# A change to a kernel

A Trainium2 kernel in raw Bass. Each change is traced through the code before it is run; then its result is given, and at the end why.

## The inputs

From the reference program:

~~~python
D_MODEL = 1024
BATCH = 1
SEQ = 128
DEPTH = 1
DEC_BATCH = 1
DEC_SEQ = 256
PAST_LEN = 128
GRID_W = 64
D_MIX = D_MODEL
D_RNN = D_MIX // 2
D_FOURIER = D_MIX - D_RNN
RNN_HEADS = 8
RNN_HEAD_DIM = D_RNN // RNN_HEADS
CONV_W = 4
CONV_LEFT = 2
RG_C = 8.0
FOURIER_GROUPS = 4
FOURIER_GROUP_DIM = D_FOURIER // FOURIER_GROUPS
D_IN = 2 * D_RNN + D_FOURIER
N_GROUPS = 4
EXPERTS_PER_GROUP = 4
N_EXPERTS = N_GROUPS * EXPERTS_PER_GROUP
TOP_K = 2
D_EXPERT = D_MODEL // 2
ALPHA = (2.0 * DEPTH) ** 0.25
BETA = (8.0 * DEPTH) ** -0.25
LN_EPS = 1e-5
N_MOD = 6
kernel_name = "hybrid_rglru_fnet_hmoe_flow_step"
~~~

The reference program's inputs, by name, type and shape:

~~~text
x_prompt: float32 [1, 128, 1024]
x_sample: float32 [1, 256, 1024]
state_rglru: float32 [1, 1, 2, 512]
c: float32 [1, 1024]
c_ctx: float32 [1024]
ln_in_g: float32 [1024]
ln_in_b: float32 [1024]
w_ada: float32 [1, 1024, 6144]
b_ada: float32 [1, 6144]
w_in: float32 [1, 1024, 1536]
conv_w: float32 [1, 4, 512]
conv_b: float32 [1, 512]
rg_wa: float32 [1, 2, 8, 64, 64]
rg_ba: float32 [1, 2, 512]
rg_wi: float32 [1, 2, 8, 64, 64]
rg_bi: float32 [1, 2, 512]
rg_lam: float32 [1, 2, 512]
fn_w: float32 [1, 4, 128, 128]
fn_b: float32 [1, 512]
w_out: float32 [1, 1024, 1024]
ln1_g: float32 [1, 1024]
ln1_b: float32 [1, 1024]
router_g_w: float32 [1, 1024, 4]
router_g_b: float32 [1, 4]
router_e_w: float32 [1, 1024, 16]
router_e_b: float32 [1, 16]
ex_w_gate: float32 [1, 16, 1024, 512]
ex_w_up: float32 [1, 16, 1024, 512]
ex_w_down: float32 [1, 16, 512, 1024]
ln2_g: float32 [1, 1024]
ln2_b: float32 [1, 1024]
~~~

## The kernel

This version passes the check below. Parts that the changes do not touch are left out, as marked.

~~~python
from contextlib import ExitStack
import numpy as np
import concourse.bass as bass
from concourse import mybir
F32 = mybir.dt.float32
F32R = mybir.dt.float32r
BF16 = mybir.dt.bfloat16
I32 = mybir.dt.int32
ALU = mybir.AluOpType
ACT = mybir.ActivationFunctionType
AX = mybir.AxisListType
P = 128
D = 1024
KD = D // P
SEQ = 128
LAT = 256
TOK = SEQ + LAT
NT = TOK // P
# ... lines 19 to 21 left out
NE = 16
# ... lines 23 to 37 left out
NP1 = 17
HALF = P // 2
# ... lines 40 to 46 stand in the diff
G2_AT = NE - 3
WROW_AT = 4
C_ID = 0
C_COD16 = 128
C_COD4 = C_COD16 + 16
C_SUM = C_COD4 + 4
# ... lines 53 to 59 stand in the diff
NDFT = F_TRI + 2 * P
A_C, A_CTX, A_BADA, A_LNG, A_LNB, A_CW, A_CB, A_L1G, A_L1B, NA = 0, 8, 16, 64, 72, 80, 96, 100, 108, 116
B_BA, B_BI, B_LAM, B_ST, B_FB, NB = 0, 8, 16, 24, 32, 36
SH1, SC1, G1, SH2, SC2, G2 = range(6)
def constants():
    c = np.zeros((P, NCONST), np.float32)
    c[:, C_ID:C_ID + P] = np.eye(P)
    c[:, C_IOTA:C_IOTA + NSLOT] = np.arange(NSLOT)
    c[:, C_COD16:C_COD16 + NE] = NE - np.arange(NE)
    c[:, C_COD4:C_COD4 + NG] = NG - np.arange(NG)
    c[:, C_ROW] = np.arange(P) % HALF
# ... lines 71 to 76 stand in the diff
        c[q::32, C_LG + q] = 1
    def dft(n):
        a = 2 * np.pi * (np.outer(np.arange(n), np.arange(n)) % n) / n
        return np.cos(a) / np.sqrt(n), np.sin(a) / np.sqrt(n)
# ... lines 81 to 94 left out
def build(nc, t):
    ctx = ExitStack()
    with ctx:
        def sem(name):
            return ctx.enter_context(nc.semaphore(name))
        def at(name, off, shape, dt=F32):
            return nc.alloc_sbuf_tensor_at(name, shape, dt, offset=off)
# ... lines 102 to 105 left out
        xn = at("xn", o, [P, NT, D])
        o += NT * D * 4
        place = [o]
        def keep(name, shape, dt=F32):
            n = int(np.prod(shape[1:])) * (2 if dt == BF16 else 4)
            n = (n + 31) // 32 * 32
            place[0] += n
            return at(name, place[0] - n, shape, dt)
        cst = keep("cst", [P, NCONST])
# ... lines 115 to 120 stand in the diff
        cond = keep("cond", [P, KD, 2])
        cond32 = keep("cond32", [P, KD, 38])
        cmod = keep("cmod", [P, 2, KD, 2])
        bga = keep("bga", [P, 16])
        spl = keep("spl", [P, 6, 8])
        stat = keep("stat", [P, NT, 16])
        stin = keep("stin", [P, 16])
        small = keep("small", [P, 8])
        pw = keep("pw", [P, 2, NT])
# ... lines 130 to 140 left out
        rt = keep("rt", [P, 8, NT, NE])
        rs = keep("rs", [P, 12, NT])
        seltmp = at("seltmp", router0, [P, TOK])
        A0 = place[0]
# ... lines 145 to 160 stand in the diff
        xs = [at("xs0", A0 + 26624, [P, KD, CAP]), at("xs1", A0 + 30720, [P, KD, CAP])]
        sg = at("sg", A0 + 34816, [P, FE])
        hid = at("hid", A0 + 36864, [P, FE])
        hTs = at("hTs", A0 + 38912, [P, KF, CAP])
# ... lines 165 to 185 left out
        fnw = at("fnw", o, [P, FG, P]); o += FG * P * 4
        hfb = at("hfb", o, [P, 2, W]); o += 2 * W * 4
# ... lines 188 to 194 stand in the diff
        o += max(3 * 4 * W * 4, 2 * D * 4)
        xc = at("xc", o, [P, CR, W]); o += CR * W * 4
        xpad = at("xpad", o, [P, CR, XW + 1])
        fold = at("fold", o, [P, FG, TOK]); o += CR * (XW + 1) * 4
# ... lines 199 to 205 left out
        PS = ctx.enter_context(nc.psum_tensor("PS", [P, 8, 512], F32))
        s = {n: sem(n) for n in (
# ... lines 208 to 218 stand in the diff
            "g2_ps g2_sb fin_done wrow_ps wrow_sb wsum_a wsum_b p_ps z_done "
# ... lines 220 to 225 stand in the diff
        def need(eng, name, value):
            if isinstance(value, int) and value <= 0:
                return
            eng.wait_ge(s[name], value)
# ... lines 230 to 247 left out
        ADA_GROUPS = [(0,), (1,), (2, 3), (4, 5), (6, 7, 8, 9), (10, 11)]
# ... lines 249 to 269 left out
        def tokens_of(eng, e):
            return eng.value_load(cnt[0:1, 1 + e:2 + e], min_val=0, max_val=TOK)
# ... lines 272 to 293 left out
        def _(sp):
            for i in range(NT):
                tokens = t["x_prompt"][0] if i == 0 else t["x_sample"][0, (i - 1) * P:i * P]
                sp.dma_start(xn[:, i, :], tokens).then_inc(x_in[i], 16)
                if i > 0:
                    sp.dma_start(pos[:, i - 1, :], t["pos"][(i - 1) * P:i * P]).then_inc(pos_in[i - 1], 16)
            for u, (src, c0) in enumerate(p1_units):
                if u >= RING:
                    sp.wait_ge(s["p1_used"], used_before.get(u, u + 1 - RING))
# ... lines 303 to 332 left out
            for i in range(NT):
                sp.wait_ge(s["fin_done"], i + 1)
                dst = t["y_prompt"][0] if i == 0 else t["y_sample"][0, (i - 1) * P:i * P]
# ... lines 336 to 338 left out
        def _(act):
# ... lines 340 to 344 left out
            def link(ins):
                n_step[0] += 1
                ins.then_inc(s["act_step"], 1)
                act.wait_ge(s["act_step"], n_step[0])
# ... lines 349 to 359 left out
            def ada_rows(g):
                act.wait_ge(s["p1_used"], ADA_COUNT[ADA_GROUPS[g][-1]])
                need(act, "modT_ps", g)
                act.copy(mrow[:, :], PS[:, ADA_BANK[g], :]).then_inc(s["mrow_sb"], 1)
# ... lines 364 to 400 left out
            for w in range(12):
                if w in GATE_WITHIN:
                    gate(GATE_WITHIN[w])
                if w % 4 == 3:
                    act.wait_ge(s["p1_used"], 5 + w // 4)
# ... lines 406 to 409 left out
                if w < 4:
                    act.copy(xpad[:, c, 2:2 + W], src).then_inc(s["win_sb"], 1)
                elif w < 8:
                    act.copy(xf[:, c, :], src).then_inc(s["win_sb"], 1)
                else:
                    act.copy(gr[:, c, :], src).then_inc(s["win_sb"], 1)
# ... lines 416 to 419 left out
                if w == 8:
                    act.wait_ge(s["maps_ps"], 1)
                    act.copy(maps[:, :, :], PS[:, 6:8, :]).then_inc(s["maps_sb"], 1)
            def z_copy(g):
                act.wait_ge(s["z_ps"], g + 1)
                if g >= 2:
                    act.wait_ge(s["f_ps"], g - 1)
                act.copy(Z[:, g % 2, :], PS[:, 6 + g % 2, 0:TOK]).then_inc(s["z_sb"], 1)
# ... lines 428 to 430 left out
            for r, n in enumerate(("ln_in_g", "ln_in_b")):
# ... lines 432 to 437 stand in the diff
            ada_rows(4)
            act.wait_ge(s["yr_done"], CR)
            act.wait_ge(s["row_ps"], 1)
            act.wait_ge(s["modT_ps"], 5)
            act.copy(mrow[0:KD, 0:2 * P], PS[0:KD, 6, 0:2 * P]).then_inc(s["row_sb"], 1)
            act.wait_ge(s["row_sb"], 1)
# ... lines 444 to 448 left out
            act.wait_ge(s["row_ps"], 2)
            act.copy(mrow[0:KD, :], PS[0:KD, 6, :]).then_inc(s["row_sb"], 1)
            act.wait_ge(s["row_sb"], 2)
            act.dma_start(t["row_scratch"][2:6].rearrange("r (k n) -> k r n", n=P),
                          mrow[0:KD, :].rearrange("k (r n) -> k r n", n=P)).then_inc(s["mod2_out"], 16)
            act.wait_ge(s["yf_sb"], FG)
# ... lines 455 to 459 left out
            for k, n in enumerate(("ln1_g", "ln1_b")):
                act.dma_start(rows[:, 6 + k, :], t[n].partition_broadcast(P)).then_inc(s["ln1_in"], 16)
            root(NT)
            def h2_copies(i):
# ... lines 464 to 489 stand in the diff
            act.activation(rt[:, 6, :, 0:NG], rt[:, 5, :, 0:NG], ACT.Exp).then_inc(s["pos_pool"], 1)
            act.activation(rs[:, 5, :], rs[:, 4, :], ACT.Exp).then_inc(s["pos_pool"], 1)
            counts = {}
            def x_in(e):
# ... lines 494 to 505 stand in the diff
                    act.copy(dst[:, 0:KD // 2, 0:HALF], xTa[:, :, bass.ds(off, HALF)])
                    act.copy(dst[:, KD // 2:, 0:HALF], xTb[:, :, bass.ds(off, HALF)]).then_inc(s["xs_ready"], 1)
                def many():
# ... lines 509 to 531 stand in the diff
                fork(act, counts[e],
                     lambda: act.activation(sg[:, 0:FE // 2], PS[:, 0, 0:FE // 2], ACT.Tanh, scale=0.5)
                     .then_inc(s["sg_done"], 1),
                     lambda: act.activation(sg[:, :], PS[:, 0, :], ACT.Tanh, scale=0.5).then_inc(s["sg_done"], 1))
            def hid_out(e):
# ... lines 537 to 539 left out
                fork(act, counts[e],
                     lambda: act.copy(hTs[:, 0:2, :], PS[:, 2, 0:2 * P].rearrange("p (c n) -> p c n", n=P))
                     .then_inc(s["hts_done"], 1),
                     lambda: act.copy(hTs[:, :, :], PS[:, 2, :].rearrange("p (c n) -> p c n", n=P))
                     .then_inc(s["hts_done"], 1))
            def y_out(e):
                used(act, unit(e, 2))
# ... lines 547 to 554 stand in the diff
                if e < LAST - 1:
                    fork(act, counts[e],
                         lambda: act.copy(dst[:, 0:512], PS[:, 3, :]).then_inc(s["yh_done"], 1),
                         lambda: act.copy(dst[:, :], both).then_inc(s["yh_done"], 1))
                    return
                act.wait_ge(s["wsum_b"], e - LAST + 2)
                w = wl[:, e % 2:e % 2 + 1]
# ... lines 562 to 569 stand in the diff
                act.wait_ge(s["g2_ps"], n + 1)
                act.copy(g2r[:, n // 2, (n % 2) * 512:(n % 2 + 1) * 512], PS[:, 7, :]).then_inc(s["g2_sb"], 1)
            for e in range(NE):
# ... lines 573 to 576 left out
                if e in (WROW_AT, WROW_AT + 1):
                    act.wait_ge(s["wrow_ps"], e - WROW_AT + 1)
                    act.copy(wrow[:, e - WROW_AT, :], PS[:, 7, 0:TOK]).then_inc(s["wrow_sb"], 1)
# ... lines 580 to 590 left out
            def again(k, pb, e):
# ... lines 592 to 594 left out
                act.copy(xs[0][:, KD // 2:, :], xTb[:, :, bass.ds(off, CAP)]).then_inc(s["ov_xs"], 1)
# ... lines 596 to 598 left out
                act.copy(hTs[:, :, :], PS[:, 2, :].rearrange("p (c n) -> p c n", n=P)).then_inc(s["ov_hts"], 1)
                act.wait_ge(s["ov_y"], k + 1)
                act.copy(yh[:, :], PS[:, 3:5, :].rearrange("p a n -> p (a n)")).then_inc(s["ov_yh"], 1)
            def moments(i):
                act.wait_ge(s["z_done"], i + 1)
                need(act, "mom_sq", i)
                act.activation(gsum[:, :], y12[:, i, :], ACT.Copy, accum_out=stat[:, i, 0:1]).then_inc(s["mom_sum"], 1)
                act.wait_ge(s["mom_sum"], i + 1)
                act.activation(stat[:, i, 1:2], stat[:, i, 0:1], ACT.Copy, scale=-1.0 / D).then_inc(s["mom_mean"], 1)
# ... lines 608 to 622 left out
        def _(dve):
# ... lines 624 to 628 left out
            def link(ins):
                step(ins)
                dve.wait_ge(s["dve_step"], n_step[0])
# ... lines 632 to 640 left out
            def token_var(i):
                dve.wait_ge(x_in[i], 16)
# ... lines 643 to 683 left out
            def mod_out(n):
                c0 = ADA[n][0] * KD + 4 * ADA[n][1]
                g = GROUP_OF[n]
                b0, size, m = ada_base(g), len(ADA_GROUPS[g]), n - ADA_GROUPS[g][0]
                dve.wait_ge(s["modT_ps"], max(g + 1, 2))
                dve.tensor_tensor(modT[:, c0:c0 + 4, :],
                                  PS[:, 7, b0:b0 + 8 * size].rearrange("p (n g s) -> p n g s", g=size, s=2)[:, :, m, :],
                                  cols[:, A_BADA + c0:A_BADA + c0 + 4].unsqueeze(2).broadcast_to([P, 4, 2]),
                                  ALU.add).then_inc(s["mod_sb"], 1)
            def modulate(hf):
# ... lines 694 to 706 left out
                for k in range(k0, k0 + 4):
                    for q, (c0, n) in enumerate(SEG):
                        last = dve.tensor_scalar(hT[:, k, c0:c0 + n], hT[:, k, c0:c0 + n], cmod[:, 0, k, q:q + 1],
# ... lines 710 to 728 left out
            def folds():
# ... lines 730 to 741 left out
                dve.nop().then_inc(s["fold_done"], 1)
# ... lines 743 to 748 left out
            def fourier_out(g):
                dve.wait_ge(s["f_ps"], g + 1)
                dve.tensor_scalar(yfs[:, g, :], PS[:, g, 0:TOK], cols[:, NA + B_FB + g:NA + B_FB + g + 1], None,
                                  ALU.add).then_inc(s["yf_sb"], 1)
            for b in range(2):
# ... lines 754 to 769 left out
                for it in range(4 * b, 4 * b + 4):
# ... lines 771 to 783 left out
                    dve.tensor_copy(stin[:, 4 * d + c:4 * d + c + 1], hfb[:, d, edge:edge + 1]).then_inc(s["state_done"], 1)
# ... lines 785 to 788 left out
                    dve.wait_ge(s["state_done"], it + 1)
                    if b:
                        fourier_out(it - 4)
            dve.wait_ge(s["p1_used"], 7)
            dve.wait_ge(s["gelu_th"], 1)
            for c in range(CR):
# ... lines 795 to 800 left out
                dve.nop().then_inc(s["yr_done"], 1)
# ... lines 802 to 807 stand in the diff
            sc2 = modT[:, SC2 * KD:SC2 * KD + KD, :]
            sh2 = modT[:, SH2 * KD:SH2 * KD + KD, :]
            g1col = cols[:, A_L1G:A_L1G + KD].unsqueeze(2).broadcast_to([P, KD, 2])
# ... lines 811 to 814 left out
            dve.tensor_tensor(sc2, sc2, g1col, ALU.mult).then_inc(s["mod2_done"], 1)
            dve.wait_ge(s["lnin_in"], 32)
            for i in range(NT):
                link(dve.tensor_tensor(xn[:, i, :], xn[:, i, :], lnin[:, 0, :], ALU.mult))
# ... lines 819 to 828 stand in the diff
                if i < NT - 1:
                    dve.wait_ge(s["mix_ps"], i + 1)
                    link(dve.tensor_tensor(m, mixed, rows[:, 1 if i else 0, :], ALU.mult))
                    link(dve.scalar_tensor_tensor(out=x, in0=x, scalar=ALPHA, in1=m, op0=ALU.mult, op1=ALU.add))
                    norm_var(x, stat[:, i, :])
                else:
                    for h in range(2):
                        to = slice(512 * h, 512 * (h + 1))
                        dve.wait_ge(s["p1_used"], 14 + h)
# ... lines 838 to 848 left out
                step(dve.scalar_tensor_tensor(out=m, in0=x, scalar=stat[:, i, 12:13], in1=rows[:, 2 + q, :],
                                              op0=ALU.subtract, op1=ALU.mult))
# ... lines 851 to 860 stand in the diff
                                   rb[:, :].unsqueeze(1).broadcast_to([P, NT, 20]), ALU.add))
# ... lines 862 to 864 left out
            def first_max(x, n, code, oh, mx, tmp):
                link(dve.tensor_reduce(mx, x, AX.X, ALU.max))
                link(dve.tensor_tensor(tmp, x, wide(mx, n), ALU.is_equal))
                cd = cst[:, code:code + n].unsqueeze(1).broadcast_to([P, NT, n])
# ... lines 869 to 876 stand in the diff
            marks = og.unsqueeze(3).broadcast_to([P, NT, NG, EPG])
# ... lines 878 to 887 left out
            dve.tensor_tensor(rs[:, 4, :], rs[:, 2, :], rs[:, 1, :], ALU.subtract).then_inc(s["assign_done"], 1)
# ... lines 889 to 895 stand in the diff
            step(dve.tensor_tensor(rt[:, 4], place_ps, oh2, ALU.mult))
            step(dve.tensor_copy(totoff[:, :, :], PS[:, 1, NT * NE:(NT + 2) * NE].rearrange("p (a e) -> p a e", e=NE)))
            dve.wait_ge(s["dve_step"], n_step[0] - 1)
            step(dve.tensor_reduce(pw[:, 0, :], rt[:, 3], AX.X, ALU.add))
# ... lines 900 to 928 stand in the diff
            step(dve.tensor_copy(cnt[:, 1:1 + NE], tot))
            for pb in range(PASSES):
                step(dve.tensor_scalar(cnt[:, 1 + NE + pb * NE:1 + NE + (pb + 1) * NE], off, float(pb * CAP),
# ... lines 932 to 937 stand in the diff
                link(dve.scalar_tensor_tensor(out=io[:, q, :], in0=tot, scalar=row, in1=io[:, q, :], op0=ALU.is_gt,
                                              op1=ALU.mult))
                dve.tensor_scalar(io[:, q, :], io[:, q, :], -1.0, None, ALU.add).then_inc(s["io_done"], 1)
# ... lines 941 to 948 left out
            dve.tensor_tensor(comb[:, :, :], rt[:, 3], rt[:, 4], ALU.add).then_inc(s["comb_done"], 1)
            counts = {}
# ... lines 951 to 968 left out
                                                      op0=ALU.mult, op1=ALU.mult).then_inc(s["hid_done"], 1))
            def choose(e):
                if e == 0:
# ... lines 972 to 978 stand in the diff
                    dve.wait_ge(s["wrow_sb"], 2)
# ... lines 980 to 987 left out
                def rows_of(q):
# ... lines 989 to 993 left out
                    dve.scalar_tensor_tensor(out=selT[e % 2][:, :], in0=Prow[:, 1, :], scalar=io[:, q, e:e + 1],
                                             in1=seltmp[:, :], op0=ALU.is_equal, op1=ALU.add).then_inc(s["selT_done"], 1)
                fork(dve, counts[e], lambda: rows_of(0), lambda: rows_of(1))
            def y_low(e):
# ... lines 998 to 1000 left out
                if e >= LAST - 1:
                    w = wl[:, e % 2:e % 2 + 1]
                    fork(dve, counts[e],
                         lambda: dve.scalar_tensor_tensor(out=low[:, 0:512], in0=PS[:, yb, :], scalar=w,
                                                          in1=high[:, 0:512].bitcast(F32), op0=ALU.mult,
                                                          op1=ALU.subtract).then_inc(s["yl_done"], 1),
                         lambda: dve.scalar_tensor_tensor(out=low[:, :], in0=PS[:, yb:yb + 2, :].rearrange("p a n -> p (a n)"),
                                                          scalar=w, in1=high[:, :].bitcast(F32), op0=ALU.mult,
                                                          op1=ALU.subtract).then_inc(s["yl_done"], 1))
                    return
                fork(dve, counts[e],
                     lambda: dve.tensor_tensor(low[:, 0:512], PS[:, 3, :], high[:, 0:512].bitcast(F32), ALU.subtract)
                     .then_inc(s["yl_done"], 1),
                     lambda: dve.tensor_tensor(low[:, :], PS[:, 3:5, :].rearrange("p a n -> p (a n)"),
                                               high[:, :].bitcast(F32), ALU.subtract).then_inc(s["yl_done"], 1))
# ... lines 1016 to 1051 left out
            def again(k, pb, e):
# ... lines 1053 to 1062 left out
                dve.scalar_tensor_tensor(out=selT[0][:, :], in0=Prow[:, 1, :], scalar=row,
                                         in1=seltmp[:, :], op0=ALU.is_equal, op1=ALU.add).then_inc(s["ov_sel"], 1)
                dve.wait_ge(s["ov_yh"], k + 1)
                dve.tensor_tensor(yl[:, :], PS[:, 3:5, :].rearrange("p a n -> p (a n)"),
                                  yh[:, :].bitcast(F32), ALU.subtract).then_inc(s["ov_yl"], 1)
# ... lines 1068 to 1086 left out
            def variance(i):
                st = stat[:, i, :]
                dve.wait_ge(s["mom_sq"], i + 1)
                dve.tensor_scalar(st[:, 13:14], st[:, 2:3], 1.0 / D, LN_EPS, ALU.mult, ALU.add).then_inc(s["var_done"], 1)
# ... lines 1091 to 1118 left out
        def _(pool):
            n_step = [0]
            def link(ins):
                n_step[0] += 1
                ins.then_inc(s["pool_step"], 1)
                pool.wait_ge(s["pool_step"], n_step[0])
# ... lines 1125 to 1139 left out
            pool.memset(wr[:, :, NG + NE:], 0.0).then_inc(s["wr_zero"], 1)
            pool.dma_start(wr[:, :, 0:NG], t["router_g_w"][0].rearrange("(k p) n -> p k n", p=P)).then_inc(s["rtr_in"], 16)
            pool.dma_start(wr[:, :, NG:NG + NE], t["router_e_w"][0].rearrange("(k p) n -> p k n", p=P)).then_inc(s["rtr_in"], 16)
            pool.dma_start(rb[:, 0:NG], t["router_g_b"].partition_broadcast(P)).then_inc(s["rtr_in"], 16)
# ... lines 1144 to 1160 stand in the diff
            pe.wait_ge(s["const_in"], 16)
            pe.wait_ge(s["rowA_in"], 16)
            pe.transpose(PS[:, 0, 0:NA], rowA[0:NA, :], cst[0:NA, C_ID:C_ID + NA])
            pe.wait_ge(s["rowB_in"], 16)
            pe.transpose(PS[:, 0, NA:NA + NB], rowB[0:NB, :], cst[0:NB, C_ID:C_ID + NB]).then_inc(s["cols_ps"], 1)
            def ada_sums(n, u):
# ... lines 1167 to 1169 left out
                first, last, m = ADA_GROUPS[g][0], ADA_GROUPS[g][-1], n - ADA_GROUPS[g][0]
# ... lines 1171 to 1178 left out
                mm.then_inc(s["p1_used"], 1)
# ... lines 1180 to 1216 left out
            def project(w, ks):
# ... lines 1218 to 1232 left out
                if ks[-1] == KD - 1:
                    mm.then_inc(s["p1_used" if w % 4 == 3 else "win_ps"], 1)
            def chan_maps():
# ... lines 1236 to 1241 left out
                mm.then_inc(s["maps_ps"], 1)
            def chan_dft(g):
                if g == 0:
                    pe.wait_ge(s["maps_sb"], 1)
                    pe.wait_ge(s["fold_done"], 1)
                if g >= 2:
                    pe.wait_ge(s["z_sb"], g - 1)
# ... lines 1249 to 1255 left out
                pe.matmul(PS[:, b, 2 * P:3 * P], nyq[:, g, HALF:], co, start=False, stop=True).then_inc(s["z_ps"], 1)
            def pos_dft(g):
                pe.wait_ge(s["z_sb"], g + 1)
# ... lines 1259 to 1263 left out
                mm.then_inc(s["f_ps"], 1)
# ... lines 1265 to 1284 left out
            for g in range(FG):
                pos_dft(g)
# ... lines 1287 to 1292 stand in the diff
            for i in range(NT):
# ... lines 1294 to 1299 stand in the diff
                            pe.wait_ge(s["yr_done"], c + 1)
                        mm = pe.matmul(PS[:, 2 * i + h, :], x,
                                       unit3(ring[(14 + h) % RING])[:, c, :], start=(n == 0), stop=(n == KD - 1))
                        if n == KD - 1 and i == NT - 1:
                            mm.then_inc(s["p1_used"], 1)
                        elif n == KD - 1 and h == 1:
                            mm.then_inc(s["mix_ps"], 1)
                        if n == 3 and (i, h) == (0, 0):
# ... lines 1308 to 1310 left out
                            mm.then_inc(s["row_ps"], 1)
                            ada_cols(4)
                        if n == KD - 1 and (i, h) == (0, 0):
                            pe.wait_ge(s["mod2_done"], 1)
                            pe.wait_ge(s["row_sb"], 1)
                            for m, (j, q) in enumerate(((SH2, 0), (SH2, 1), (SC2, 0), (SC2, 1))):
                                mm = pe.transpose(PS[0:KD, 6, m * P:(m + 1) * P], modT[:, j * KD:(j + 1) * KD, q], ident)
                            mm.then_inc(s["row_ps"], 1)
            def h2_cols(i):
                pe.wait_ge(s["h2_done"], i + 1)
                for k in range(KD):
                    mm = pe.transpose(PS[:, 2 * i + k // 4, (k % 4) * P:(k % 4 + 1) * P], tts[i][:, k * P:(k + 1) * P], ident)
                mm.then_inc(s["h2T_ps"], 1)
            def logit_parts(i):
                pe.wait_ge(s["h2T_sb"], i + 1)
# ... lines 1326 to 1329 left out
                mm.then_inc(s["lgp_ps"], 1)
            def logits(i):
                pe.wait_ge(s["lgp_sb"], i + 1)
                return pe.matmul(PS[:, 0, 20 * i:20 * i + 20], mrow[:, i * P:(i + 1) * P], cst[:, C_LG:C_LG + 20],
                                 start=True, stop=True)
            pe.wait_ge(s["row_sb"], 2)
# ... lines 1336 to 1338 left out
            pe.wait_ge(s["wr_zero"], 1)
# ... lines 1340 to 1342 left out
            logits(1)
# ... lines 1344 to 1351 stand in the diff
            pe.wait_ge(s["tri_done"], 1)
            pe.wait_ge(s["assign_done"], 2)
            for i in range(NT + 2):
# ... lines 1355 to 1358 left out
                if i < NT:
                    for j in range(NT):
# ... lines 1361 to 1393 stand in the diff
                if j == 0:
                    counts[e] = tokens_of(pe, e)
                    need(pe, "silu_done", e)
# ... lines 1397 to 1402 stand in the diff
                    for k in range(KD):
# ... lines 1404 to 1411 left out
                fork(pe, counts[e], few, many)
            def turn(e):
                pe.wait_ge(s["hid_done"], e + 1)
                need(pe, "hts_done", e)
                if e == 0:
                    pe.wait_ge(s["prow_sb"], 1)
                def tiles(n):
                    for c in range(n):
                        mm = pe.transpose(PS[:, 2, c * P:(c + 1) * P], hid[:, c * P:(c + 1) * P], ident)
                    mm.then_inc(s["ht_ps"], 1)
                fork(pe, counts[e], lambda: tiles(2), lambda: tiles(4))
# ... lines 1423 to 1482 left out
            def weight_row(q):
                if q:
                    pe.wait_ge(s["wrow_sb"], q)
                pe.wait_ge(s["comb_done"], 1)
# ... lines 1487 to 1490 left out
            def g2_row(n):
# ... lines 1492 to 1494 left out
                for k in range(KF):
                    mm = pe.matmul(PS[:, 7, k * P:(k + 1) * P],
                                   modT[:, G2 * KD + 4 * (n % 2) + k, n // 2:n // 2 + 1].broadcast_to([P, P]), ident,
                                   start=True, stop=True)
# ... lines 1499 to 1505 stand in the diff
                    combine(e - 1, 0)
# ... lines 1507 to 1567 left out
def kernel(**inputs):
# ... lines 1569 to 1581 left out
    t = {n: nc.dram_tensor("in_" + n, a.shape, mybir.dt.from_np(a.dtype), kind="ExternalInput").ap()
         for n, a in arrays.items()}
    outs = {"y_prompt": (1, SEQ, D), "y_sample": (1, LAT, D), "new_state": (8, P)}
# ... lines 1585 to 1590 stand in the diff
~~~

## The check

Each version is built for the chip and then run in the instruction-level simulator with its race detector on. The run must end, and the outputs must be finite and agree with the reference within bounds. A version can fail by a data race, a semaphore race, a deadlock, NaN or inf, wrong values, a read of memory that it has not written, or a refusal by the build. The simulator fills memory that was never written with NaN and refuses most reads of bytes that still belong to an earlier tile.

## Change 1, to the kernel above

~~~diff
--- before.py
+++ after.py
@@ -40,7 +40,7 @@
 CAP = P
 PASSES = TOK // CAP
 NSLOT = 2 * TOK
-HS = NSLOT // 2
+ST = NSLOT // P
 XCOL = NSLOT + CAP
 NU = 3 * NE
 LAST = NE - 1
@@ -53,7 +53,8 @@
 C_LG = C_SUM + 2
 C_ROW = C_LG + NG + NE
 C_SEG = C_ROW + 4
-C_IOTA = C_SEG + 3 * NE
+C_TOK = C_SEG + 3 * NE
+C_IOTA = C_TOK + NT
 NCONST = C_IOTA + NSLOT
 F_CH, F_CTX, F_LAT = 0, 256, 384
 F_TRI = F_LAT + 2 * LAT
@@ -71,6 +72,8 @@
     for pb in range(PASSES):
         c[:, C_ROW + 1 + pb] = np.arange(P) + pb * CAP
     c[:, C_SEG:C_SEG + 3 * NE] = (np.arange(3 * NE) % NE != 0)
+    for i in range(NT):
+        c[:, C_TOK + i] = np.arange(P) + i * P - TOK // 2
     for q in range(2):
         c[q::32, C_SUM + q] = 1
     for q in range(NG + NE):
@@ -115,6 +118,8 @@
         tri_ones = keep("tri_ones", [P, 2, P], BF16)
         marks16 = keep("marks16", [P, NT, NE], BF16)
         before16 = keep("before16", [P, NT, NE], BF16)
+        tok16 = keep("tok16", [P, NT], BF16)
+        slot_tok = keep("slot_tok", [P, ST], I32)
         modT = keep("modT", [P, 6 * KD, 2])
         mrow = keep("mrow", [P, 512])
         cols = keep("cols", [P, NA + NB])
@@ -145,16 +150,15 @@
         tts3 = at("tts3", A0 + 6144, [P, NT, D])
         tts = [tts3[:, i, :] for i in range(NT)]
         h2T = at("h2T", A0 + 18432, [P, KD, TOK])
-        h2H = at("h2H", A0 + 30720, [P, NT, D], F32R)
-        h2L = at("h2L", A0 + 43008, [P, NT, D], F32R)
+        xg = [at(f"xg{n}", A0 + 30720 + n * D * 4, [P, D]) for n in range(ST)]
         B0 = A0 + 39296
         rows0 = A0 + 55296
         wrow = cst[:, C_IOTA:C_IOTA + NSLOT].rearrange("p (q n) -> p q n", q=2)
         end = rows0 + 8 * D * 4
         assert end <= base + nc.sbuf_bytes_remaining
-        sel = at("sel", A0, [P, NT, NSLOT], F32R)
+        sel = at("sel", A0, [P, 2, NT, NSLOT], BF16)
+        strow = at("strow", A0, [P, P])
         Prow = at("Prow", A0 + 9216, [P, 2, TOK])
-        selA = at("selA", A0 + 26624, [P, 2, HS])
         xTa = at("xTa", A0 + 12288, [P, KD // 2, XCOL])
         xTb = at("xTb", rows0, [P, KD // 2, XCOL])
         assert 12288 + KD // 2 * XCOL * 4 <= 26624 and KD // 2 * XCOL * 4 <= 16384
@@ -188,7 +192,6 @@
         nyq = at("nyq", o, [P, FG, HALF + P]); o += FG * (HALF + P) * 4
         assert o <= end
         rows = at("rows", rows0, [P, 8, D])
-        strow = at("strow", rows0 + 4 * D * 4, [P, P])
         o = A0
         gtmp = at("gtmp", o, [P, 3, 4, W])
         pos = at("pos", o, [P, 2, D])
@@ -208,11 +211,11 @@
             "const_in iota_in rowA_in rowB_in lnin_in wbd_in smallw_in ln1_in ln2_in rtr_in cols_ps "
             "cols_sb cond_done zeroed ln_xhat xT_ps xT_sb mrow_sb modT_ps mod_sb h_done win_ps win_sb "
             "conv_done gate_ps gate_act rec_v mult_done q_done ta_done sq_done scan_done gelu_t gelu_th "
-            "gelu_done yr_done maps_ps maps_sb fold_done z_ps z_sb f_ps yf_sb row_ps row_sb mix_ps x1n "
+            "gelu_done yr_done maps_ps maps_sb fold_done z_ps z_sb f_ps yf_sb row_ps row_sb mix_ps "
             "g1_out g1_in mod2_out sc2_in sh2_in "
-            "x1_done h2_done mod2_done h2hi h2lo h2T_ps h2T_sb lg_ps assign_done rank_ps route_done "
+            "x1_done h2_done h2_out mod2_done h2T_ps h2T_sb lg_ps assign_done rank_ps route_done "
             "pos_pool p1_used state_done st_ps st_row st_out tri_done dve_step act_step pool_step "
-            "pw_done selA_done sel_done prow_ps prow_sb disp_ps disp_sb tail0 lgp_ps lgp_sb wr_zero io_done comb_done "
+            "pw_done sel_done tok_done idx_ps idx_sb prow_ps prow_sb xg_ps xg_sb tail0 lgp_ps lgp_sb wr_zero io_done comb_done "
             "unit_used xs_ready sg_done silu_done hid_done ht_ps hts_done yh_done yl_done selA2 selT_done "
             "c_ps acc_done main_done ov_in ov_xs ov_g ov_u ov_sg ov_silu ov_hid ov_ht ov_hts ov_y ov_yh "
             "ov_yl ov_selA ov_sel ov_c ov_part ov_acc "
@@ -220,6 +223,7 @@
             "out_done var_done root_done mom_sum mom_mean mom_sq").split()}
         pos_in = [sem(f"pos_in{i}") for i in range(NT - 1)]
         x_in = [sem(f"x_in{i}") for i in range(NT)]
+        xg_in = [sem(f"xg_in{n}") for n in range(ST)]
         ring_in = [sem(f"ring_in{k}") for k in range(SLOTS)]
         def unit3(buf, n=512):
             return buf[:, :].rearrange("p (k n) -> p k n", n=n)
@@ -432,6 +436,7 @@
                 act.dma_start(lnin[:, r, :], t[n + "_row"].partition_broadcast(P)).then_inc(s["lnin_in"], 16)
             act.wait_ge(s["smallw_in"], 32)
             act.copy(tri_ones[:, :, :], dft[:, F_TRI:].rearrange("p (a n) -> p a n", n=P)).then_inc(s["tri_done"], 1)
+            act.copy(tok16[:, :], cst[:, C_TOK:C_TOK + NT]).then_inc(s["tok_done"], 1)
             ada_rows(3)
             act.wait_ge(s["gelu_t"], CR)
             act.activation(xf[:, :, :], xf[:, :, :], ACT.Tanh, scale=float(np.sqrt(2 / np.pi))).then_inc(s["gelu_th"], 1)
@@ -464,26 +469,24 @@
                 act.wait_ge(s["h2T_ps"], i + 1)
                 act.copy(h2T[:, :, i * P:(i + 1) * P], PS[:, 2 * i:2 * i + 2, :].rearrange("p a (k n) -> p (a k) n", n=P))\
                     .then_inc(s["h2T_sb"], 1)
-            def h2_high(i):
+            def h2_store(i):
                 act.wait_ge(s["h2_done"], i + 1)
-                if i == 0:
-                    act.wait_ge(s["p1_used"], 15)
-                act.copy(h2H[:, i, :], tts[i]).then_inc(s["h2hi"], 1)
+                act.dma_start(t["h2_rows"][i * P:(i + 1) * P], tts[i]).then_inc(s["h2_out"], 16)
             def logit_copies(i):
                 act.wait_ge(s["lgp_ps"], i + 1)
                 act.copy(mrow[:, i * P:(i + 1) * P], PS[:, 6 + i % 2, i * P:(i + 1) * P]).then_inc(s["lgp_sb"], 1)
             root(NT + 1)
+            h2_store(0)
             h2_copies(0)
             h2_copies(1)
             act.wait_ge(s["modT_ps"], 5)
             logit_copies(0)
             logit_copies(1)
+            h2_store(1)
             root(NT + 2)
-            h2_high(0)
-            h2_high(1)
+            h2_store(2)
             h2_copies(2)
             logit_copies(2)
-            h2_high(2)
             act.wait_ge(s["lg_ps"], 1)
             ada_rows(5)
             act.wait_ge(s["assign_done"], 1)
@@ -494,12 +497,9 @@
                 n = counts[e] = tokens_of(act, e)
                 off = act.value_load(cnt[0:1, 1 + NE + e:2 + NE + e], min_val=0, max_val=NSLOT)
                 dst = xs[e % 2]
-                if e == 0:
-                    act.wait_ge(s["disp_sb"], KD)
-                    act.wait_ge(s["sel_done"], 2 * NT)
+                if e == 1:
+                    act.wait_ge(s["xg_sb"], ST)
                     act.wait_ge(s["tail0"], 1)
-                if e == 1:
-                    act.wait_ge(s["disp_sb"], 2 * KD)
                 if e >= 2:
                     used(act, unit(e - 2, 1))
                 def few():
@@ -509,23 +509,18 @@
                     act.copy(dst[:, 0:KD // 2, :], xTa[:, :, bass.ds(off, CAP)])
                     act.copy(dst[:, KD // 2:, :], xTb[:, :, bass.ds(off, CAP)]).then_inc(s["xs_ready"], 1)
                 fork(act, n, few, many)
-            def x_out(n):
-                h, k = n // KD, n % KD
-                act.wait_ge(s["disp_ps"], n + 1)
-                dst = (xTa if k < KD // 2 else xTb)[:, k % (KD // 2), h * HS:(h + 1) * HS]
-                act.copy(dst, PS[:, 4 + n % 4, 0:HS]).then_inc(s["disp_sb"], 1)
-            act.wait_ge(s["route_done"], 1)
-            for n in range(KD):
+            def rows_in(n):
+                b = 4 + 2 * (n % 2)
+                act.wait_ge(s["xg_ps"], n + 1)
                 if n == 0:
-                    act.wait_ge(s["h2lo"], NT)
-                    act.wait_ge(s["lg_ps"], 1)
-                x_out(n)
+                    act.copy(xs[0][:, :, :], PS[:, b:b + 2, :].rearrange("p a (k n) -> p (a k) n", n=P)).then_inc(s["xs_ready"], 1)
+                act.copy(xTa[:, :, n * P:(n + 1) * P], PS[:, b, :].rearrange("p (k n) -> p k n", n=P))
+                act.copy(xTb[:, :, n * P:(n + 1) * P], PS[:, b + 1, :].rearrange("p (k n) -> p k n", n=P)).then_inc(s["xg_sb"], 1)
+            act.wait_ge(s["h2_out"], 16 * NT)
             act.wait_ge(s["prow_ps"], 1)
             act.copy(Prow[:, :, :], PS[:, 2:4, 0:TOK]).then_inc(s["prow_sb"], 1)
-            for n in range(KD, 2 * KD):
-                if n == KD + 1:
-                    x_in(0)
-                x_out(n)
+            for n in range(3):
+                rows_in(n)
             def gate_tanh(e):
                 used(act, unit(e, 0))
                 need(act, "hid_done", e)
@@ -547,8 +542,6 @@
                 if e < LAST:
                     need(act, "c_ps", NT * e)
                 need(act, "yl_done", e)
-                if e == 0:
-                    act.wait_ge(s["disp_sb"], 2 * KD)
                 dst = y_parts(e)[0]
                 yb = y_bank(e)
                 both = PS[:, yb:yb + 2, :].rearrange("p a n -> p (a n)")
@@ -562,8 +555,12 @@
                 fork(act, counts[e],
                      lambda: act.activation(dst[:, 0:512], PS[:, yb, :], ACT.Copy, scale=w).then_inc(s["yh_done"], 1),
                      lambda: act.activation(dst[:, :], both, ACT.Copy, scale=w).then_inc(s["yh_done"], 1))
+            act.wait_ge(s["route_done"], 1)
+            counts[0] = tokens_of(act, 0)
+            gate_tanh(0)
+            for n in range(3, ST):
+                rows_in(n)
             x_in(1)
-            gate_tanh(0)
             def g2_copy(n):
                 if n == 0:
                     used(act, unit(NE - 2, 0))
@@ -802,6 +799,8 @@
                 if c == 1:
                     mod_out(4)
                     mod_out(5)
+            dve.wait_ge(s["st_ps"], 1)
+            dve.tensor_copy(strow[0:8, :], PS[0:8, 5, 0:P]).then_inc(s["st_row"], 1)
             for n in range(6, 10):
                 mod_out(n)
             dve.wait_ge(s["mod_sb"], 10)
@@ -819,10 +818,14 @@
                 step(dve.tensor_tensor(xn[:, i, :], xn[:, i, :], lnin[:, 1, :], ALU.add))
             dve.wait_ge(s["g1_in"], 16)
             dve.wait_ge(s["dve_step"], n_step[0])
-            def low_part(i):
-                dve.wait_ge(s["h2hi"], i + 1)
-                dve.wait_ge(s["h2_done"], i + 1)
-                dve.tensor_tensor(h2L[:, i, :], tts[i], h2H[:, i, :].bitcast(F32), ALU.subtract).then_inc(s["h2lo"], 1)
+            def x1_rows(i):
+                x = xn[:, i, :]
+                if i == 0:
+                    dve.wait_ge(s["ln1_in"], 32)
+                link(dve.scalar_tensor_tensor(out=x, in0=x, scalar=stat[:, i, 12:13], in1=rows[:, 6, :],
+                                              op0=ALU.subtract, op1=ALU.mult))
+                dve.scalar_tensor_tensor(out=x, in0=x, scalar=stat[:, i, 13:14], in1=rows[:, 7, :],
+                                         op0=ALU.mult, op1=ALU.add).then_inc(s["x1_done"], 1)
             for i in range(NT):
                 x, m = xn[:, i, :], tts[i]
                 mixed = PS[:, 2 * i:2 * i + 2, :].rearrange("p a n -> p (a n)")
@@ -851,10 +854,7 @@
                 norm_root(stat[:, i, :])
                 dve.scalar_tensor_tensor(out=m, in0=m, scalar=stat[:, i, 13:14], in1=rows[:, 4 + q, :],
                                          op0=ALU.mult, op1=ALU.add).then_inc(s["h2_done"], 1)
-                dve.tensor_scalar(x, x, stat[:, i, 12:13], stat[:, i, 13:14], ALU.subtract, ALU.mult)\
-                    .then_inc(s["x1n"], 1)
-            low_part(0)
-            low_part(1)
+            x1_rows(0)
             dve.wait_ge(s["lg_ps"], 1)
             dve.wait_ge(s["rtr_in"], 64)
             link(dve.tensor_tensor(lg[:, :, :], PS[:, 0, 0:NT * 20].rearrange("p (i n) -> p i n", n=20),
@@ -869,8 +869,6 @@
                 link(dve.tensor_tensor(tmp, tmp, cd, ALU.mult))
                 link(dve.tensor_reduce(rs[:, 11, :], tmp, AX.X, ALU.max))
                 link(dve.tensor_tensor(oh, cd, wide(rs[:, 11, :], n), ALU.is_equal))
-            dve.wait_ge(s["st_ps"], 1)
-            dve.tensor_copy(strow[0:8, :], PS[0:8, 2, 128:256]).then_inc(s["st_row"], 1)
             og, oh1, oh2, asg = rt[:, 0, :, 0:NG], rt[:, 1], rt[:, 2], marks16[:, :, :]
             first_max(gl, NG, C_COD4, og, rs[:, 0, :], rt[:, 4, :, 0:NG])
             link(dve.tensor_tensor(rt[:, 5, :, 0:NG], gl, wide(rs[:, 0, :], NG), ALU.subtract))
@@ -889,7 +887,6 @@
             link(dve.tensor_tensor_scan(rt[:, 3].rearrange("p i e -> p (i e)"), cst[:, C_SEG:C_SEG + NT * NE],
                                         rt[:, 4].rearrange("p i e -> p (i e)"), 0.0, ALU.mult, ALU.add))
             dve.tensor_tensor(before16[:, :, :], rt[:, 3], rt[:, 4], ALU.subtract).then_inc(s["assign_done"], 1)
-            low_part(2)
             dve.wait_ge(s["rank_ps"], 1)
             place_ps = PS[:, 1, 0:NT * NE].rearrange("p (i e) -> p i e", e=NE)
             step(dve.tensor_tensor(rt[:, 3], place_ps, oh1, ALU.mult))
@@ -900,29 +897,25 @@
             step(dve.tensor_reduce(pw[:, 1, :], rt[:, 4], AX.X, ALU.add))
             dve.wait_ge(s["dve_step"], n_step[0])
             dve.nop().then_inc(s["pw_done"], 1)
-            def pick(m):
-                h, i = m // NT, m % NT
-                need(dve, "sel_done", m - 1)
-                dve.tensor_scalar(selA[:, m % 2, :], cst[:, C_IOTA + h * HS:C_IOTA + (h + 1) * HS], pw[:, 0, i:i + 1],
-                                  None, ALU.is_equal).then_inc(s["selA_done"], 1)
-            def pick2(m):
-                h, i = m // NT, m % NT
-                dve.wait_ge(s["selA_done"], m + 1)
-                if m == 0:
-                    dve.wait_ge(s["h2lo"], NT)
-                    dve.wait_ge(s["h2T_ps"], NT)
-                dve.scalar_tensor_tensor(out=sel[:, i, h * HS:(h + 1) * HS], in0=cst[:, C_IOTA + h * HS:C_IOTA + (h + 1) * HS],
-                                         scalar=pw[:, 1, i:i + 1], in1=selA[:, m % 2, :], op0=ALU.is_equal, op1=ALU.add)\
-                    .then_inc(s["sel_done"], 1)
+            def pick(n):
+                to = slice(n * P, (n + 1) * P)
+                for q in range(2):
+                    for i in range(NT):
+                        last = dve.tensor_scalar(sel[:, q, i, to], cst[:, C_IOTA + n * P:C_IOTA + (n + 1) * P],
+                                                 pw[:, q, i:i + 1], None, ALU.is_equal)
+                last.then_inc(s["sel_done"], 1)
+            def token_of_slot(n):
+                dve.wait_ge(s["idx_ps"], n + 1)
+                dve.tensor_scalar(slot_tok[:, n:n + 1], PS[:, n % 2, 256 + n:257 + n], float(TOK // 2), None, ALU.add)\
+                    .then_inc(s["idx_sb"], 1)
             dve.wait_ge(s["iota_in"], 16)
+            dve.wait_ge(s["h2_out"], 16 * NT)
+            dve.wait_ge(s["st_out"], 16)
             pick(0)
-            for m in range(1, 2 * NT):
-                pick(m)
-                pick2(m - 1)
-                if m == NT:
-                    for n in range(10, 12):
-                        mod_out(n)
-            pick2(2 * NT - 1)
+            for n in range(10, 12):
+                mod_out(n)
+            token_of_slot(0)
+            pick(1)
             tot, off = totoff[:, 0, :], totoff[:, 1, :]
             link(dve.tensor_reduce(small[:, 0:1], tot, AX.X, ALU.max))
             step(dve.tensor_copy(cnt[:, 0:1], small[:, 0:1]))
@@ -932,6 +925,14 @@
                                        float(NSLOT), ALU.add, ALU.min))
             dve.wait_ge(s["dve_step"], n_step[0])
             dve.nop().then_inc(s["route_done"], 1)
+            token_of_slot(1)
+            for n in (2, 4):
+                pick(n)
+                pick(n + 1)
+                token_of_slot(n)
+                token_of_slot(n + 1)
+            x1_rows(1)
+            x1_rows(2)
             for q in range(1 + PASSES):
                 row = cst[:, C_ROW + q:C_ROW + q + 1]
                 link(dve.tensor_scalar(io[:, q, :], off, row, 1.0, ALU.add, ALU.add))
@@ -972,7 +973,7 @@
                     dve.wait_ge(s["io_done"], 1 + PASSES)
                     dve.wait_ge(s["prow_sb"], 1)
                     dve.wait_ge(s["comb_done"], 1)
-                    dve.wait_ge(s["disp_sb"], 2 * KD)
+                    dve.wait_ge(s["xg_ps"], ST)
                 need(dve, "selT_done", e)
                 need(dve, "c_ps", NT * (e - 1))
                 if e == LAST - 1:
@@ -1144,17 +1145,15 @@
             pool.dma_start(rb[:, NG:], t["router_e_b"].partition_broadcast(P)).then_inc(s["rtr_in"], 16)
             pool.wait_ge(s["st_row"], 1)
             pool.dma_start(t["new_state"], strow[0:2 * CR, :]).then_inc(s["st_out"], 16)
-            pool.wait_ge(s["st_out"], 16)
             pool.wait_ge(s["lg_ps"], 1)
-            pool.wait_ge(s["h2lo"], NT)
+            pool.wait_ge(s["h2_out"], 16 * NT)
             pool.memset(xTa[:, :, NSLOT:], 0.0)
             pool.memset(xTb[:, :, NSLOT:], 0.0).then_inc(s["tail0"], 1)
-            pool.wait_ge(s["sel_done"], 2 * NT)
-            pool.wait_ge(s["ln1_in"], 32)
-            for i in range(NT):
-                pool.wait_ge(s["x1n"], i + 1)
-                link(pool.tensor_tensor(xn[:, i, :], xn[:, i, :], rows[:, 6, :], ALU.mult))
-                pool.tensor_tensor(xn[:, i, :], xn[:, i, :], rows[:, 7, :], ALU.add).then_inc(s["x1_done"], 1)
+            for n in range(ST):
+                pool.wait_ge(s["idx_sb"], n + 1)
+                pool.indirect_dma_start(xg[n][:, :], None, t["h2_rows"][:, :],
+                                        bass.IndirectOffsetOnAxis(ap=slot_tok[:, n:n + 1], axis=0)).then_inc(xg_in[n], 16)
+            pool.wait_ge(s["st_out"], 16)
         @block.tensor
         def _(pe):
             ident = cst[:, C_ID:C_ID + P]
@@ -1287,6 +1286,8 @@
                 if g + 2 < FG:
                     chan_dft(g + 2)
             ada_cols(3)
+            pe.wait_ge(s["state_done"], 8)
+            pe.transpose(PS[0:8, 5, 0:P], stin[:, 0:8], ident).then_inc(s["st_ps"], 1)
             for n in range(6, 10):
                 ada_sums(n, n + 3)
             pe.wait_ge(s["yf_sb"], FG)
@@ -1294,6 +1295,8 @@
                 for h in range(2):
                     if i == 0:
                         p1_loaded(pe, 13 + h)
+                    if i == NT - 1:
+                        pe.wait_ge(s["st_row"], 1)
                     for n, c in enumerate((4, 5, 6, 7, 0, 1, 2, 3)):
                         x = mixT[:, c, i * P:(i + 1) * P] if c < CR else yfs[:, c - CR, i * P:(i + 1) * P]
                         if h == 0 and i == 0 and c < CR:
@@ -1344,8 +1347,6 @@
             h2_cols(2)
             logit_parts(2)
             logits(2).then_inc(s["lg_ps"], 1)
-            pe.wait_ge(s["state_done"], 8)
-            pe.transpose(PS[0:8, 2, 128:256], stin[:, 0:8], ident).then_inc(s["st_ps"], 1)
             ada_sums(10, 15)
             ada_sums(11, 16)
             ada_cols(5)
@@ -1361,33 +1362,36 @@
                         mm = pe.matmul(PS[:, 1, NE * i:NE * (i + 1)], tri_ones[:, 1, :], before16[:, j, :],
                                        start=False, stop=(j == NT - 1))
             mm.then_inc(s["rank_ps"], 1)
-            def dispatch(n):
-                h, k = n // KD, n % KD
-                if n >= 4:
-                    pe.wait_ge(s["disp_sb"], n - 3)
-                for i in range(NT):
-                    if k == 0:
-                        pe.wait_ge(s["sel_done"], h * NT + i + 1)
-                    for part in (h2H, h2L):
-                        mm = pe.matmul(PS[:, 4 + n % 4, 0:HS], part[:, i, k * P:(k + 1) * P],
-                                       sel[:, i, h * HS:(h + 1) * HS], start=(i == 0 and part is h2H),
-                                       stop=(i == NT - 1 and part is h2L))
-                mm.then_inc(s["disp_ps"], 1)
-            pe.wait_ge(s["h2hi"], NT)
-            pe.wait_ge(s["h2lo"], NT)
-            for n in range(KD):
-                if n == 3:
+            def token_ids(n):
+                pe.wait_ge(s["sel_done"], n + 1)
+                need(pe, "idx_sb", n - 1)
+                for q in range(2):
+                    for i in range(NT):
+                        mm = pe.matmul(PS[:, n % 2, 256 + n:257 + n], sel[:, q, i, n * P:(n + 1) * P], tok16[:, i:i + 1],
+                                       start=(q == 0 and i == 0), stop=(q == 1 and i == NT - 1))
+                mm.then_inc(s["idx_ps"], 1)
+            def x_rows(n):
+                pe.wait_ge(xg_in[n], 16)
+                if n == 1:
                     pe.wait_ge(s["mod_sb"], 12)
-                dispatch(n)
+                if n >= 2:
+                    pe.wait_ge(s["xg_sb"], n - 1)
+                for k in range(KD):
+                    mm = pe.transpose(PS[:, 4 + 2 * (n % 2) + k // 4, (k % 4) * P:(k % 4 + 1) * P],
+                                      xg[n][:, k * P:(k + 1) * P], ident)
+                mm.then_inc(s["xg_ps"], 1)
+            pe.wait_ge(s["tok_done"], 1)
+            token_ids(0)
             pe.wait_ge(s["pw_done"], 1)
-            pe.wait_ge(s["st_row"], 1)
             for q in range(2):
                 for i in range(NT):
                     mm = pe.matmul(PS[:, 2 + q, i * P:(i + 1) * P], pw[:, q, i:i + 1].broadcast_to([P, P]), ident,
                                    start=True, stop=True)
             mm.then_inc(s["prow_ps"], 1)
-            for n in range(KD, 2 * KD):
-                dispatch(n)
+            for n in range(1, ST):
+                token_ids(n)
+            x_rows(0)
+            x_rows(1)
             counts = {}
             def project_in(e, j):
                 v = unit(e, j)
@@ -1397,6 +1401,8 @@
                     pe.wait_ge(s["xs_ready"], e + 1)
                 else:
                     need(pe, "hid_done", e)
+                    if e == 0:
+                        pe.wait_ge(s["idx_sb"], ST)
                 loaded(pe, v)
                 w, x = weights(v), xs[e % 2]
                 def few():
@@ -1499,7 +1505,11 @@
                 mm.then_inc(s["g2_ps"], 1)
             pe.wait_ge(s["route_done"], 1)
             project_in(0, 0)
+            x_rows(2)
+            x_rows(3)
             project_in(0, 1)
+            x_rows(4)
+            x_rows(5)
             for e in range(LAST):
                 project_in(e + 1, 0)
                 if e:
@@ -1585,6 +1595,7 @@
     for n, shape in outs.items():
         t[n] = nc.dram_tensor("out_" + n, shape, F32, kind="ExternalOutput").ap()
     t["row_scratch"] = nc.dram_tensor("row_scratch", (6, D), F32, kind="Internal").ap()
+    t["h2_rows"] = nc.dram_tensor("h2_rows", (TOK, D), F32, kind="Internal").ap()
     build(nc, t)
     r = _run(nc, [{"in_" + n: a for n, a in arrays.items()}], core_ids=[0]).results[0]
     return (r["out_y_prompt"], r["out_y_sample"], r["out_new_state"].reshape(1, 1, 2, DR))
~~~

### Trace

1. Hunks in order.
- `HS` becomes `ST = NSLOT // P`. NSLOT = 2·384 = 768, so ST = 6.
- `C_TOK` adds NT = 3 constant columns, and `NCONST` grows by 3.
- `constants()` fills `C_TOK + i` with p + 128·i − 192.
- New kept tiles `tok16` [128,3] bf16 and `slot_tok` [128,6] int32.
- `h2H`, `h2L`, `selA` are dropped. `xg[0..5]` (4096 B each) start at A0+30720. `sel` becomes bf16 [128,2,3,768] at A0, and `strow` moves to A0.
- The old `strow` placement is removed.
- Semaphores: `h2_out tok_done idx_ps idx_sb xg_ps xg_sb` and `xg_in[0..5]` are added; `x1n h2hi h2lo selA_done disp_ps disp_sb` go.
- ACT: copy into `tok16`; `h2_store` DMA to `h2_rows`; new `x_in` waits; `rows_in` from banks 4 to 7; a `y_out` wait removed; `gate_tanh(0)` moved before `rows_in(3..5)`.
- DVE: `strow` copy moved early (bank 5); `x1_rows` replaces the Pool LN1; `pick` and `token_of_slot` (banks 0 and 1); `choose` waits on `xg_ps`.
- Pool: six indirect gathers into `xg`.
- PE: state transpose to bank 5; an `st_row` wait; `token_ids`, `x_rows`; an `idx_sb` wait in `project_in(0,1)`; `x_rows(2..5)` interleaved.
- DRAM: `h2_rows` (384,1024) fp32.

2. Space and values. `sel` holds 2·3·768·2 = 9216 B and ends exactly where `Prow` starts. `xg[5]` ends at 30720 + 24576 = 55296 = `rows0`. `A0` grows by under 100 bytes; the limit total cannot be formed. Token codes run from −192 to 191, exact in bf16. Each slot column of `sel` holds a single 1, so `PS + 192` is the token index 0..383, inside `h2_rows`.

3. Operands. `token_ids` multiplies bf16 by bf16 into fp32 PSUM, six matmuls with `start` on the first. `token_of_slot` has one PSUM input and an int32 SBUF output. The gather is issued from Pool, fp32 to fp32, destination SBUF. These fit the engine rules.

4. Does `strow` at A0 meet `gtmp` or `sel`? The DVE copy follows the `yr_done` loop, whose body is left out. The `new_state` DMA waits `st_row`, and `pick(0)` stands behind `dve.wait_ge(s["st_out"], 16)`, so `sel` overwrites `strow` only after the store landed. Bank 5 is rewritten by the mix group i = 2, h = 1 behind `pe.wait_ge(s["st_row"], 1)`. DVE reaches `st_ps` after `mod_out(5)`, which needs `modT_ps` from `ada_cols(3)`, issued before the transpose, so no cycle arises here.

5. Is `h2_rows` complete before the gathers? Three stores each add 16 to `h2_out`; ACT, DVE and Pool all wait for 48, the full count. That also frees `tts3` (A0+6144 to 18432) for `sel`, `Prow` and `xTa`. The PE reads of `tts` completed before `h2T_sb`, upstream of `lg_ps`.

6. Banks 0 and 1 in `token_ids`. Trip 0 writes bank 0 column 256 after `sel_done` 1, long after DVE read the logits. Trip 1 writes bank 1 after `pick(1)`; the rank reads finished under the `dve_step` wait before `pw_done`. Trip 2 needs `idx_sb` ≥ 1, trip 5 needs `idx_sb` ≥ 4, in each case the read of the same bank two trips earlier. `project_in(0,0)` writes bank 0 behind `xs_ready` ≥ 1, which follows gather 0 and so implies only `idx_sb` ≥ 1. The last bank 0 reader is `token_of_slot(4)`, which posts `idx_sb` = 5. Before `project_in(0,0)` PE has waited `need(idx_sb, 4)` and `xg_in[1]` only. The new wait `idx_sb ≥ ST` sits in the j = 1 branch. The PE's bank for j = 0 is in lines left out, but `gate_tanh` reads `PS[:, 0, ...]` after `unit(e, 0)`, so j = 0 writes bank 0. Does anything order that write after the DVE read of `PS[:, 0, 260:261]`? `route_done` is posted before `token_of_slot(1)`. `mod_sb` 12 is earlier still. `need(pe, "silu_done", 0)` returns at once. `xs_ready` 1 comes from `rows_in(0)`, whose ACT waits are `h2_out`, `prow_ps`, `xg_ps` 1. No printed wait reaches `idx_sb` 5. The Trainium skill, "PSUM — Partial Sum Buffer", states that a TensorE write and a VectorE read of one bank and quadrant collide even at disjoint columns; the `many` path also overwrites column 260. This pair is unordered, though in time DVE reads right after `idx_ps` 5, well ahead of two gathers and 16 transposes.

7. `xg` against the tiles that share its bytes. `xs1` is A0+30720 to 34816, equal to `xg[0]`. `sg` (34816 to 36864) and `hid` (36864 to 38912) make up `xg[1]`. `hTs` starts in `xg[2]`. `x_in(1)` waits `xg_sb` ≥ 6, covering `xg[0]`. `gate_tanh(0)` writes `sg` after ACT waited `xg_ps` 3 in `rows_in(2)`, so `x_rows(1)` has completed. `hid` follows `sg_done`, and `hTs` follows `turn(0)`, after `x_rows(5)` completes in matmul order. These close.

8. `rows_in` writes. `xTb` sits on `rows[0:4]`, last read by DVE before `h2_done` 3, which `h2_store(2)` waited for. `xTa` spans 12288 to 26624 over `h2T`, read by `logit_parts` before `lg_ps`. `xs0` at 26624 to 30720 is the tail of `h2T`, equally free. `x1_rows` reads rows 6 and 7, beyond `xTb`. `xs[0]` takes slots 0 to 127, which is expert 0 at offset 0.

9. Banks 4 to 7 in `x_rows`. Trip 0 uses banks 4 and 5, trip 1 banks 6 and 7 behind `mod_sb` 12, trips 2 to 5 wait `xg_sb` ≥ n − 1. The removed `disp_sb` wait in `y_out(0)` is covered by ACT having issued `rows_in(5)` earlier; the PE down-projection into banks 3 and 4 is in lines left out.

10. Any cycle? PE: `project_in(0,0)`, `x_rows(2)` (needs `xg_sb` 1), `x_rows(3)` (`xg_sb` 2), `project_in(0,1)`, `x_rows(4)` (`xg_sb` 3), `x_rows(5)` (`xg_sb` 4). ACT: `rows_in(0..2)`, `gate_tanh(0)`, `rows_in(3..5)`. Each wait is met by an earlier item. `xs_ready` reaches 1 in `rows_in(0)` and 2 in `x_in(1)`. DVE posts all six `idx_sb` before any expert work. `x1_done` still counts 3 from one engine.

11. `x1_rows(0)` rewrites `xn[:,0]`, last read by the `step` instruction of trip 0; later linked waits on `dve_step` cover it. The arithmetic (x − mean)·g·rstd + b equals the old form.

12. Weighing. Indices and counts close on printed lines, and no cycle appears. The open place is step 6: the added `idx_sb ≥ 6` wait guards bank 1 for j = 1, while bank 0 is written by `project_in(0,0)` with only `idx_sb` ≥ 4 known and its last reader posting 5. The order is missing on every schedule, so the race detector is expected to report the PE write of bank 0 against the DVE read in `token_of_slot(4)`.

Verdict before the run: it fails with a data race (chance of passing: 22 in 100).

### Result

The version failed with a data race.

~~~text
PsumBankConflict: PSUM bank conflict (core 0): PE WRITE(PS) and the earlier DVE READ(PS) both use PSUM bank 0, partitions 0-31, and nothing orders them: the earlier instruction is DVE instruction #311 and engine PE is only synchronized with DVE instructions through #310.
Prior Instruction I-2266 : DVE TensorScalarPtr wait:S[idx_ps]>=5 out=[dt.int32@slot_tok_61_set+4:[[6, 128], [1, 1]]] in=[dt.float32@PS_set+260:[[4096, 128], [1, 1]], 192] op0=AluOpType.add reverse0=False op1=AluOpType.bypass reverse1=False apply_transpose=False is_tensor_scalar_addr=False is_scalar_tensor_tensor=False is_tensor_tensor_scan=False negate_second_output=False  update:S[idx_sb]++1
Current Instruction I-4055 :  PE Matmult out=[dt.float32@PS_set:[[4096, 128], [1, 512]]] in=[dt.float32@ring0_49_set:[[4096, 128], [1, 512]], dt.float32@xs0_100_set:[[1024, 128], [1, 128]]] start_tensor_calc=True stop_tensor_calc=False tile_size=(128, 128) tile_position=(0, 0) 
~~~

## Trying a fix

Step 6 found this fault. DVE #311 is `token_of_slot(4)`: `idx_ps` ≥ 5, column 260, bank 0. PE I-4055 is the first matmul of `project_in(0, 0)`. #310 fits `pick(5)`, known through `sel_done` 6. The repair tried here supplies `idx_sb` ≥ 5 before `project_in(0, 0)`; j = 1 already waits for 6.

~~~diff
--- before.py
+++ after.py
@@ -1505,4 +1505,5 @@
                 mm.then_inc(s["g2_ps"], 1)
             pe.wait_ge(s["route_done"], 1)
+            pe.wait_ge(s["idx_sb"], ST - 1)
             project_in(0, 0)
             x_rows(2)
~~~

`idx_sb` 5 is posted by the bank 0 read itself, so the PE write now follows it. Bank 1 keeps the j = 1 wait for `ST`. No cycle arises: PE issues all six `token_ids` before this wait, and DVE needs only `idx_ps` to reach `token_of_slot(4)`. No count or space changes. The remaining risk is a later fault hidden by this one, in the interleaved `x_rows`, the `xg` aliases or the left-out expert lines. Chance of passing: 82 in 100.

The patched version passed the check.

The run confirms that `idx_sb` ≥ 5 before `project_in(0, 0)` orders the reported pair and that no deadlock follows; the patched version was not run on a chip. The patch cures the fault and gives up only the overlap of that projection with the read. The same wait could stand in the j = 0 branch for e = 0. "DVE needs only `idx_ps`" holds from `route_done` on; `iota_in`, `h2_out` and `st_out` are waited for earlier.

## Why change 1 failed

The rule comes from the Trainium skill, "PSUM — Partial Sum Buffer": two engines on one bank and quadrant at once collide, whatever the columns. In the passing kernel the last printed DVE read of bank 0, the logits, preceded `route_done`, which PE waits for before `project_in(0, 0)`.

A chip is exposed too: a late DVE read can collide or, on the `many` path, find column 260 overwritten, and either can give wrong gather rows for slots 512 to 639. No run shows how often.

The trace in hindsight. Step 6 decided it and named the reported pair. It holds two false statements. "implies only `idx_sb` ≥ 1": `xs_ready` 1 follows `x_rows(0)`, issued after `token_ids(5)`, so it implies 4. "`need(idx_sb, 4)` and `xg_in[1]` only": PE had also waited for `sel_done` ≥ 6, `xg_in[0]`, `mod_sb` ≥ 12 and `route_done`. None reaches 5, so the finding stands.

Bank 0 for j = 0 was inferred from `gate_tanh`; the message confirms it. Steps 4, 7 and 9, and bank 1 for j = 1 in step 12, rested on left-out lines. Step 9 leaned on ACT issue order, and step 6's timing remark was a guess, not run: gathers 0 and 1 are issued on `idx_sb` 1 and 2, so they may land before `idx_ps` 5. The patched version passed with that one wait added, so no second fault showed.

To carry over. When a change puts new short-lived results into a PSUM bank that a later matmul reuses, find the last reader of each such bank, compute the semaphore value it posts, and check that the next writer of that same bank is ordered after it, by a wait for that value or for something that can only follow it.
